# A change to a kernel

A Trainium2 kernel in Tile. Each change is traced through the code before it is run; then its result is given, and at the end why.

## The reference

~~~python
import numpy as np
def setup_inputs():
    n_experts, capacity, hidden, expert_hidden = 8, 256, 512, 2048
    return {
        "x": np.random.randn(n_experts, capacity, hidden).astype(np.float32),
        "w1": np.random.randn(n_experts, hidden, expert_hidden).astype(np.float32),
        "w2": np.random.randn(n_experts, expert_hidden, hidden).astype(np.float32),
        "b1": np.random.randn(n_experts, expert_hidden).astype(np.float32),
        "b2": np.random.randn(n_experts, hidden).astype(np.float32),
    }
def reference(x: np.ndarray, w1: np.ndarray, w2: np.ndarray,
              b1: np.ndarray, b2: np.ndarray) -> np.ndarray:
    h = np.matmul(x, w1) + b1[:, np.newaxis, :]
    h = np.maximum(h, 0)
    return (np.matmul(h, w2) + b2[:, np.newaxis, :]).astype(np.float32)
import numpy as _np_drawn
_drawn = setup_inputs
def setup_inputs():
    _np_drawn.random.seed(5911908)
    return _drawn()
~~~

## The kernel

This version passes the check below.

~~~python
from contextlib import ExitStack
import concourse.bass as bass
import concourse.tile as tile
from concourse import bass_utils, mybir
from concourse._compat import with_exitstack
@with_exitstack
def kernel_body(
    ctx: ExitStack,
    tc: tile.TileContext,
    x: bass.AP,
    w1: bass.AP,
    w2: bass.AP,
    b1: bass.AP,
    b2: bass.AP,
    out: bass.AP,
):
    nc = tc.nc
    fp32 = mybir.dt.float32
    fp16 = mybir.dt.float16
    relu = mybir.ActivationFunctionType.Relu
    PE = mybir.EngineType.PE
    E, T, H = x.shape
    M = w1.shape[2]
    P = 128
    nTB = T // P
    nKC = H // P
    nJ = M // P
    half = nJ // 2
    B = 32
    nB = P // B
    LAG = 3
    NW = 3
    NPH = 4
    GROUPS = {0: 4, 4: 2}
    HALVED = (E - 2, E - 1)
    X_LOADS = {2: 2, 4: 4}
    group_of = {first + i: (first, n) for first, n in GROUPS.items() for i in range(n)}
    def sbuf(name, shape, dtype):
        return ctx.enter_context(nc.sbuf_tensor(name, shape, dtype))
    def sem(name):
        return ctx.enter_context(nc.semaphore(name=name))
    ones1 = sbuf("ones1", [1, P], fp16)
    warm = sbuf("warm", [1, P], fp16)
    b2_sb = sbuf("b2_sb", [1, E * H], fp16)
    b1_rows = sbuf("b1_rows", [E * nB, M // nB], fp32)
    b1T = sbuf("b1T", [P, nJ * B + nB - 1], fp32)
    w1_sb = sbuf("w1_sb", [P, NW * nKC * M], fp16)
    w2_sb = sbuf("w2_sb", [P, NW * nJ * H], fp16)
    xT = sbuf("xT", [P, 2 * nKC * T], fp16)
    hT = sbuf("hT", [P, (LAG + 1) * nJ * T], fp16)
    x32 = [sbuf(f"x32_{e}", [P, nTB, H], fp32) for e in range(2)]
    x16 = {}
    for e in range(2):
        x16[e] = (sbuf(f"x_{e}", [P, nTB, H], fp16), 0, nTB)
    x_group = {}
    for first, n in X_LOADS.items():
        R = n * T // P
        x_group[first] = sbuf(f"x_{first}", [P, R, H], fp16)
        for i in range(n):
            x16[first + i] = (x_group[first], i * (P // n), R)
    results = {}
    for first, n in GROUPS.items():
        t = sbuf(f"out_{first}", [P, n * nTB, H], fp32)
        for i in range(n):
            results[first + i] = t
    results[E - 2], results[E - 1] = x32
    ph = ctx.enter_context(nc.psum_tensor("ph", [P, NPH, H], fp32))
    po = ctx.enter_context(nc.psum_tensor("po", [P, 2 * nTB * H], fp32))
    s_last = sem("last_stores")
    nc.vector.sem_inc(s_last, 16 * len(HALVED))
    section = ctx.enter_context(ExitStack())
    section.enter_context(tc.tile_critical(
        sync_engine=mybir.EngineType.SP, no_gpsimd_drain=True))
    landed = {}
    def load(engine, key, **kw):
        landed[key] = sem(f"d_{key}")
        engine.dma_start(**kw).then_inc(landed[key], 16)
    s_ones = sem("ones")
    s_self = sem("dve_self")
    s_b1 = sem("b1T")
    s_xT = sem("xT")
    s_ph = sem("ph")
    s_credit = sem("ph_free")
    s_po = sem("po")
    s_out = [sem(f"out{tb}") for tb in range(nTB)]
    s_go = sem("weights")
    for e in range(2):
        load(nc.sync, f"x{e}", out=x32[e][:], in_=x[e].rearrange("(p tb) h -> p tb h", tb=nTB))
    def load_x(first):
        n = X_LOADS[first]
        R = n * T // P
        load(nc.gpsimd, f"x{first}", out=x_group[first][:],
             in_=x[first : first + n].rearrange("e (p r) h -> (e p) r h", r=R))
    def load_w1(e):
        if e >= NW:
            nc.gpsimd.wait_ge(s_ph, nJ * (e - NW + 1))
        at = e % NW * nKC * M
        load(nc.gpsimd, f"w1_{e}",
             out=w1_sb[:, at : at + nKC * M].rearrange("p (kc m) -> p kc m", kc=nKC),
             in_=w1[e].rearrange("(p kc) m -> p kc m", kc=nKC))
    def load_w2(e):
        if e >= NW:
            nc.gpsimd.wait_ge(s_po, nTB * (e - NW + 1))
        dst = w2_sb[:, e % NW * nJ * H : (e % NW + 1) * nJ * H].rearrange("p (j h) -> p j h", j=nJ)
        src = w2[e].rearrange("(p j) h -> p j h", j=nJ)
        size = half if e in HALVED else nJ
        for lo in range(0, nJ, size):
            load(nc.gpsimd, f"w2_{e}_{lo}", out=dst[:, lo : lo + size], in_=src[:, lo : lo + size])
    def flush(first):
        n = GROUPS[first]
        for tb in range(nTB):
            nc.gpsimd.wait_ge(s_out[tb], first + n)
        load(nc.gpsimd, f"out{first}", in_=results[first][:],
             out=out[first : first + n].rearrange("e (p r) h -> (e p) r h", r=n * nTB))
    load_w1(0)
    load(nc.gpsimd, "b2", out=b2_sb[:],
         in_=b2.rearrange("e h -> (e h)").rearrange("(o f) -> o f", o=1))
    for s in range(1, E + LAG - 1):
        if s < E:
            if s in X_LOADS:
                load_x(s)
            load_w1(s)
        if s >= LAG:
            load_w2(s - LAG)
    load_w2(E - 1)
    tc.wait_critical_data_deps()
    for first in GROUPS:
        flush(first)
    nc.vector.sem_inc(s_last, -16 * len(HALVED))
    nc.vector.memset(ones1[:], 1.0).then_inc(s_ones, 1)
    nc.scalar.wait_ge(s_ones, 1)
    nc.scalar.activation(out=warm[:], in_=ones1[:], func=relu)
    load(nc.scalar, "b1", out=b1_rows[:], in_=b1.rearrange("e (b i) -> (e b) i", b=nB))
    def transposes(e):
        t, p0, R = x16[e]
        n = R // nTB
        if e >= 2:
            first = max(f for f in X_LOADS if f <= e)
            nc.vector.wait_ge(landed[f"x{first}"], 16)
            nc.vector.wait_ge(s_ph, nJ * (e - 1))
        mine = xT[:, e % 2 * nKC * T : (e % 2 + 1) * nKC * T].rearrange("p (kc t) -> p kc t", kc=nKC)
        last = None
        for g in range(T // R // B):
            src = t[p0 + B * g : p0 + B * (g + 1)]
            for b in range(nB):
                block = src[:, :, b * (H // nB) : (b + 1) * (H // nB)].rearrange(
                    "p (n tb) (i kc) -> p tb kc n i", tb=nTB, kc=nKC)
                dst = mine[b * B : (b + 1) * B].rearrange(
                    "p kc (tb g i n) -> p tb g kc n i", tb=nTB, i=B, n=n)
                if n == 1:
                    last = nc.vector.transpose(out=dst[:, :, g, :, 0, :], in_=block[:, :, :, 0, :])
                    continue
                for tb in range(nTB):
                    last = nc.vector.transpose(out=dst[:, tb, g], in_=block[:, tb])
        last.then_inc(s_xT, 1)
    def evict(e, tb):
        engine = nc.scalar if tb else nc.vector
        copy = nc.scalar.copy if tb else nc.vector.tensor_copy
        first, n = group_of.get(e, (e, 1))
        rows = P // n
        at = (e - first) * rows
        engine.wait_ge(s_po, nTB * e + tb + 1)
        for k in range(n):
            bank = (e % 2 * nTB + tb) * H
            last = copy(out=results[e][at : at + rows, k * nTB + tb, :],
                        in_=po[k * rows : (k + 1) * rows, bank : bank + H])
        last.then_inc(s_out[tb], 1)
    for e in range(2):
        nc.vector.wait_ge(landed[f"x{e}"], 16)
        nc.vector.tensor_copy(out=x16[e][0][:], in_=x32[e][:]).then_inc(s_self, 1)
        nc.vector.wait_ge(s_self, e + 1)
        if e == 0:
            transposes(e)
    nc.vector.wait_ge(landed["b1"], 16)
    for b in range(nB):
        last = nc.vector.transpose(
            out=b1T[b * B : (b + 1) * B, nB - 1 - b : nB - 1 - b + nJ * B],
            in_=b1_rows[:].rearrange("r (i j) -> r j i", j=nJ),
        )
    last.then_inc(s_b1, 1)
    for s in range(E + LAG):
        if s + 1 < E:
            transposes(s + 1)
        if s >= LAG:
            evict(s - LAG, 0)
    nc.scalar.wait_ge(s_b1, 1)
    for s in range(E + LAG):
        if s < E:
            split = group_of.get(s, (s, 1))[1]
            if s > LAG:
                nc.scalar.wait_ge(s_po, nTB * (s - LAG))
            for j in range(nJ):
                at = (s % (LAG + 1) * nJ + j) * T
                bias_at = j * B + s * nB + nB - 1
                nc.scalar.wait_ge(s_ph, nJ * s + j + 1)
                nc.scalar.activation(
                    out=hT[:, at : at + T].rearrange("p (tb k i) -> p tb k i", tb=nTB, k=split),
                    in_=ph[:, j % NPH, 0:T].rearrange("p (tb i k) -> p tb k i", tb=nTB, k=split),
                    func=relu,
                    bias=b1T[:, bias_at : bias_at + 1],
                    scale=1.0,
                ).then_inc(s_credit, 1)
        if s >= LAG:
            evict(s - LAG, 1)
    def go(key, n=1):
        nc.sync.wait_ge(landed[key], 16)
        nc.sync.sem_inc(s_go, n)
    def store(e, p0, p1, engine):
        dst = out[e].rearrange("(p r) h -> p r h", r=nTB)
        engine.dma_start(out=dst[p0:p1], in_=results[e][p0:p1]).then_inc(s_last, 16)
    for s in range(E + LAG):
        if s == 0:
            nc.sync.wait_ge(landed["b2"], 16)
        if s < E:
            nc.sync.wait_ge(s_xT, s + 1)
            go(f"w1_{s}")
        e = s - LAG
        if e >= 2:
            for tb in range(nTB):
                nc.sync.wait_ge(s_out[tb], e - 1)
        if e >= 0 and e not in HALVED:
            go(f"w2_{e}_0", 2)
        elif e == E - 2:
            go(f"w2_{e}_0")
            go(f"w2_{e}_{half}")
        elif e == E - 1:
            go(f"w2_{e}_0")
            for tb in range(nTB):
                nc.sync.wait_ge(s_out[tb], e)
            store(E - 2, 0, P, nc.sync)
            go(f"w2_{e}_{half}")
    for tb in range(nTB):
        nc.sync.wait_ge(s_out[tb], E)
    store(E - 1, 0, P, nc.sync)
    for first in GROUPS:
        nc.sync.wait_ge(landed[f"out{first}"], 16)
    nc.tensor.sem_inc(s_credit, NPH)
    nc.tensor.wait_ge(s_ones, 1)
    def take(s, n=1):
        nc.tensor.wait_ge(s, n).then_inc(s, -n)
    def at(value, most):
        return nc.tensor.snap(value.with_bounds(min_val=0, max_val=most))
    with nc.Fori(0, E + LAG, 1, engines=[PE]) as s:
        nc.tensor.wait_ge(s_credit, NPH)
        w_at = at(s % NW * (nKC * M), (NW - 1) * nKC * M)
        with nc.tensor.If(s < E):
            x_at = at((s & 1) * (nKC * T), nKC * T)
            take(s_go)
            with nc.Fori(w_at, w_at + nJ, half, engines=[PE]) as w_from:
                w_from = w_from.with_bounds(min_val=0, max_val=(NW - 1) * nKC * M + half)
                for j in range(half):
                    for kc in range(nKC):
                        last = nc.tensor.matmul(
                            ph[:, j % NPH, 0:T],
                            w1_sb[:, bass.ds(w_from + (kc * M + j), P, nJ)],
                            xT[:, bass.ds(x_at + kc * T, T)],
                            start=(kc == 0),
                            stop=(kc == nKC - 1),
                        )
                        if kc == 0:
                            last.wait_op(s_credit, j + 1, "sem-ge")
                    last.then_inc(s_ph, 1)
                nc.tensor.sem_inc(s_credit, -half)
        with nc.tensor.If(s >= LAG):
            b_at = at((s - LAG) * H, (E - 1) * H)
            h_at = at(((s + 1) & LAG) * (nJ * T), LAG * nJ * T)
            p_at = at(((s + 1) & 1) * (nTB * H), nTB * H)
            for lo in range(0, nJ, half):
                take(s_go)
                with nc.Fori(h_at, h_at + T, P, engines=[PE]) as h_from:
                    h_from = h_from.with_bounds(min_val=0, max_val=LAG * nJ * T + T - P)
                    o_at = at(p_at + (h_from & P) * (H // P), (2 * nTB - 1) * H)
                    bank = po[:, bass.ds(o_at, H)]
                    if lo == 0:
                        nc.tensor.matmul(bank, ones1[:], b2_sb[:, bass.ds(b_at, H)],
                                         start=True, stop=False)
                    for j in range(lo, lo + half):
                        last = nc.tensor.matmul(
                            bank,
                            hT[:, bass.ds(h_from + j * T, P)],
                            w2_sb[:, bass.ds(w_at + j * H, H)],
                            start=False,
                            stop=(j == nJ - 1),
                        )
                    if lo:
                        last.then_inc(s_po, 1)
    section.close()
    nc.sync.wait_ge(s_last, 16 * len(HALVED))
_INS = ['x', 'w1', 'w2', 'b1', 'b2']
_OUTS = [((8, 256, 512), 'float32')]
def kernel(**inputs):
    import numpy as _np
    import concourse.bacc as _bacc
    import concourse.tile as _tile
    from concourse import mybir as _mybir
    from concourse.bass_utils import run_bass_kernel_spmd as _run
    nc = _bacc.Bacc("TRN2", target_bir_lowering=False, num_devices=1)
    arrays, args = {}, []
    for name in _INS:
        a = _np.ascontiguousarray(inputs[name])
        if a.dtype.kind in "iu":
            a = a.astype(_np.int64)
        arrays[f"in_{name}_dram"] = a
        args.append(nc.dram_tensor(f"in_{name}_dram", a.shape, _mybir.dt.from_np(a.dtype), kind="ExternalInput").ap())
    for i, (shape, dtype) in enumerate(_OUTS):
        dt = _mybir.dt.from_np(_np.dtype(dtype))
        args.append(nc.dram_tensor(f"out_{i}_dram", shape, dt, kind="ExternalOutput").ap())
    with _tile.TileContext(nc) as tc:
        kernel_body(tc, *args)
    r = _run(nc, [arrays], core_ids=[0])
    got = tuple(r.results[0][f"out_{i}_dram"] for i in range(len(_OUTS)))
    return got[0]
~~~

## The check

Each version is built for the chip and then run in the instruction-level simulator with its race detector on. The run must end, and the outputs must be finite and agree with the reference within bounds. A version can fail by a data race, a semaphore race, a deadlock, NaN or inf, wrong values, a read of memory that it has not written, or a refusal by the build. The simulator fills memory that was never written with NaN and refuses most reads of bytes that still belong to an earlier tile. Tile gives a tile its slot at its first write; tiles of one tag take their slots in the order in which the code first writes them, while other ready work may be reordered; a deadlock over slots is found when the kernel is built.

## Change 1, to the kernel above

~~~diff
--- before.py
+++ after.py
@@ -66,26 +66,58 @@
     results[E - 2], results[E - 1] = x32
     ph = ctx.enter_context(nc.psum_tensor("ph", [P, NPH, H], fp32))
     po = ctx.enter_context(nc.psum_tensor("po", [P, 2 * nTB * H], fp32))
-    s_last = sem("last_stores")
-    nc.vector.sem_inc(s_last, 16 * len(HALVED))
-    section = ctx.enter_context(ExitStack())
-    section.enter_context(tc.tile_critical(
-        sync_engine=mybir.EngineType.SP, no_gpsimd_drain=True))
     landed = {}
     def load(engine, key, **kw):
         landed[key] = sem(f"d_{key}")
         engine.dma_start(**kw).then_inc(landed[key], 16)
-    s_ones = sem("ones")
-    s_self = sem("dve_self")
-    s_b1 = sem("b1T")
     s_xT = sem("xT")
     s_ph = sem("ph")
     s_credit = sem("ph_free")
     s_po = sem("po")
     s_out = [sem(f"out{tb}") for tb in range(nTB)]
     s_go = sem("weights")
+    s_last = sem("last_stores")
+    nc.vector.sem_inc(s_last, 16 * len(HALVED))
+    def transposes(e):
+        t, p0, R = x16[e]
+        n = R // nTB
+        if e >= 2:
+            first = max(f for f in X_LOADS if f <= e)
+            nc.vector.wait_ge(landed[f"x{first}"], 16)
+            nc.vector.wait_ge(s_ph, nJ * (e - 1))
+        mine = xT[:, e % 2 * nKC * T : (e % 2 + 1) * nKC * T].rearrange("p (kc t) -> p kc t", kc=nKC)
+        last = None
+        for g in range(T // R // B):
+            src = t[p0 + B * g : p0 + B * (g + 1)]
+            for b in range(nB):
+                block = src[:, :, b * (H // nB) : (b + 1) * (H // nB)].rearrange(
+                    "p (n tb) (i kc) -> p tb kc n i", tb=nTB, kc=nKC)
+                dst = mine[b * B : (b + 1) * B].rearrange(
+                    "p kc (tb g i n) -> p tb g kc n i", tb=nTB, i=B, n=n)
+                if n == 1:
+                    last = nc.vector.transpose(out=dst[:, :, g, :, 0, :], in_=block[:, :, :, 0, :])
+                    continue
+                for tb in range(nTB):
+                    last = nc.vector.transpose(out=dst[:, tb, g], in_=block[:, tb])
+        return last
+    nc.vector.memset(ones1[:], 1.0)
+    tc.keep_in_program_order(nc.scalar.activation(out=warm[:], in_=ones1[:], func=relu))
+    tc.keep_in_program_order(nc.scalar.dma_start(
+        out=b1_rows[:], in_=b1.rearrange("e (b i) -> (e b) i", b=nB)))
     for e in range(2):
-        load(nc.sync, f"x{e}", out=x32[e][:], in_=x[e].rearrange("(p tb) h -> p tb h", tb=nTB))
+        nc.sync.dma_start(out=x32[e][:], in_=x[e].rearrange("(p tb) h -> p tb h", tb=nTB))
+    for e in range(2):
+        nc.vector.tensor_copy(out=x16[e][0][:], in_=x32[e][:])
+        if e == 0:
+            transposes(e)
+    for b in range(nB):
+        nc.vector.transpose(
+            out=b1T[b * B : (b + 1) * B, nB - 1 - b : nB - 1 - b + nJ * B],
+            in_=b1_rows[:].rearrange("r (i j) -> r j i", j=nJ),
+        )
+    section = ctx.enter_context(ExitStack())
+    section.enter_context(tc.tile_critical(
+        sync_engine=mybir.EngineType.SP, no_gpsimd_drain=True))
     def load_x(first):
         n = X_LOADS[first]
         R = n * T // P
@@ -127,32 +159,7 @@
     for first in GROUPS:
         flush(first)
     nc.vector.sem_inc(s_last, -16 * len(HALVED))
-    nc.vector.memset(ones1[:], 1.0).then_inc(s_ones, 1)
-    nc.scalar.wait_ge(s_ones, 1)
-    nc.scalar.activation(out=warm[:], in_=ones1[:], func=relu)
-    load(nc.scalar, "b1", out=b1_rows[:], in_=b1.rearrange("e (b i) -> (e b) i", b=nB))
-    def transposes(e):
-        t, p0, R = x16[e]
-        n = R // nTB
-        if e >= 2:
-            first = max(f for f in X_LOADS if f <= e)
-            nc.vector.wait_ge(landed[f"x{first}"], 16)
-            nc.vector.wait_ge(s_ph, nJ * (e - 1))
-        mine = xT[:, e % 2 * nKC * T : (e % 2 + 1) * nKC * T].rearrange("p (kc t) -> p kc t", kc=nKC)
-        last = None
-        for g in range(T // R // B):
-            src = t[p0 + B * g : p0 + B * (g + 1)]
-            for b in range(nB):
-                block = src[:, :, b * (H // nB) : (b + 1) * (H // nB)].rearrange(
-                    "p (n tb) (i kc) -> p tb kc n i", tb=nTB, kc=nKC)
-                dst = mine[b * B : (b + 1) * B].rearrange(
-                    "p kc (tb g i n) -> p tb g kc n i", tb=nTB, i=B, n=n)
-                if n == 1:
-                    last = nc.vector.transpose(out=dst[:, :, g, :, 0, :], in_=block[:, :, :, 0, :])
-                    continue
-                for tb in range(nTB):
-                    last = nc.vector.transpose(out=dst[:, tb, g], in_=block[:, tb])
-        last.then_inc(s_xT, 1)
+    nc.vector.sem_inc(s_xT, 1)
     def evict(e, tb):
         engine = nc.scalar if tb else nc.vector
         copy = nc.scalar.copy if tb else nc.vector.tensor_copy
@@ -165,25 +172,11 @@
             last = copy(out=results[e][at : at + rows, k * nTB + tb, :],
                         in_=po[k * rows : (k + 1) * rows, bank : bank + H])
         last.then_inc(s_out[tb], 1)
-    for e in range(2):
-        nc.vector.wait_ge(landed[f"x{e}"], 16)
-        nc.vector.tensor_copy(out=x16[e][0][:], in_=x32[e][:]).then_inc(s_self, 1)
-        nc.vector.wait_ge(s_self, e + 1)
-        if e == 0:
-            transposes(e)
-    nc.vector.wait_ge(landed["b1"], 16)
-    for b in range(nB):
-        last = nc.vector.transpose(
-            out=b1T[b * B : (b + 1) * B, nB - 1 - b : nB - 1 - b + nJ * B],
-            in_=b1_rows[:].rearrange("r (i j) -> r j i", j=nJ),
-        )
-    last.then_inc(s_b1, 1)
     for s in range(E + LAG):
         if s + 1 < E:
-            transposes(s + 1)
+            transposes(s + 1).then_inc(s_xT, 1)
         if s >= LAG:
             evict(s - LAG, 0)
-    nc.scalar.wait_ge(s_b1, 1)
     for s in range(E + LAG):
         if s < E:
             split = group_of.get(s, (s, 1))[1]
@@ -235,7 +228,6 @@
     for first in GROUPS:
         nc.sync.wait_ge(landed[f"out{first}"], 16)
     nc.tensor.sem_inc(s_credit, NPH)
-    nc.tensor.wait_ge(s_ones, 1)
     def take(s, n=1):
         nc.tensor.wait_ge(s, n).then_inc(s, -n)
     def at(value, most):
@@ -285,6 +277,7 @@
                     if lo:
                         last.then_inc(s_po, 1)
     section.close()
+    tc.no_sync_barrier()
     nc.sync.wait_ge(s_last, 16 * len(HALVED))
 _INS = ['x', 'w1', 'w2', 'b1', 'b2']
 _OUTS = [((8, 256, 512), 'float32')]
~~~

### Trace

1. The diff, hunk by hunk.
- Hunk 1: `s_ones`, `s_self`, `s_b1` are removed. `transposes` moves up and returns `last`. The `ones1` memset, the `warm` activation, the `b1_rows` load, both `x32` loads, both casts to `x16`, `transposes(0)` into `xT` half 0 and the four `b1T` transposes now stand before `tile_critical`, with no manual semaphores. `tc.keep_in_program_order` wraps two ScalarE instructions.
- Hunk 2: the old block after `flush` goes; a bare `nc.vector.sem_inc(s_xT, 1)` follows the `s_last` decrement.
- Hunk 3: the waits on `d_x0`, `d_x1`, `s_self`, `d_b1`, `s_b1` go; `then_inc(s_xT, 1)` is attached by the caller.
- Hunk 4: `nc.tensor.wait_ge(s_ones, 1)` goes.
- Hunk 5: `tc.no_sync_barrier()` is added before the final `s_last` wait.

2. Removed waits and the pair each one guarded.
- `s_ones`: memset to `warm` read (ScalarE), memset to bias matmul (TensorE).
- `d_x0`, `d_x1`: DMA into `x32[e]` to cast.
- `s_self`: cast to transposes, both on VectorE.
- `d_b1`: DMA into `b1_rows` to the `b1T` transposes.
- `s_b1`: `b1T` writes to the activation bias read.
- `s_xT` first increment: `transposes(0)` to expert 0 matmuls.

3. Pairs with both ends outside the section. Memset to `warm`, `x32[e]` DMA to cast, cast 0 to `transposes(0)`, `b1_rows` DMA to `b1T` transposes. All are traced under `tc` outside `tile_critical`, where Tile records read-after-write from the access history and emits the waits. Each reader is written after its writer: `dma_start(out=x32[e])` precedes `tensor_copy(... in_=x32[e][:])`, which precedes `transposes(e)`. With `e == 0` the branch `if e >= 2` is skipped, so no lookup of `landed["x0"]` occurs; inside, `transposes(1)` skips it too, and `first` is 2 or 4 afterwards, both keys made by `load_x`.

4. The four `b1T` writes. Block b writes partitions 32b..32b+31, columns 3-b to 3-b+512, inside 515 columns. Partitions are disjoint, so reordering among them changes nothing. Bias column `j*32 + s*4 + 3` runs from 3 to 511; block 3 covers 0..511 and block 0 covers 3..514. Every bias read lands on written bytes once the writes are complete.

5. Pairs that cross into the section. Writers outside: `ones1`, `x16[1]`, `xT` half 0, `b1T`; the casts also read `x32`, which `evict` overwrites for experts 6 and 7. Question: does anything order the readers inside? The candidate is `tc.wait_critical_data_deps()`. Its body is not printed and the Trainium skill does not say what it emits. Its position is printed: before it stand only the GpSimd loads into `w1_sb`, `b2_sb`, `x_group`, `w2_sb`, none of which the moved block touches. Every instruction of the section that touches the moved buffers is written after it: `transposes(1)` to `transposes(7)`, the activations, `evict`, the stores, the matmuls. The moved block therefore supplies exactly the outside producers that this line names.

6. Can that line close a cycle? GpSimd reaches it only after `load_w1(3)` waits `s_ph >= 16` and `load_w2(7)` waits `s_po >= 10`, which need TensorE running. If all engines met at that line, the passing code would have stopped there as well, since the same GpSimd waits stood before it; so it is no rendezvous with GpSimd. The new waits point at instructions outside the section, which depend on nothing inside. After the line GpSimd runs `flush(0)` (`s_out >= 4`) and `flush(4)` (`s_out >= 6`), long after the moved block ends. No cycle appears.

7. `s_xT` counts. VectorE order: bare increment (value 1), then trip s=0 `transposes(1)` gives 2, s=3 `transposes(4)` gives 5, s=6 `transposes(7)` gives 8. SyncE waits `s_xT >= s + 1`: 1 at s=0, 5 at s=4, 8 at s=7. Total 8 against a last wait of 8. All increments come from one queue, so value k+1 still belongs to expert k.

8. Is the bare increment a completion signal for `transposes(0)`? The Trainium skill, "PSUM — Partial Sum Buffer", warns that a sequencer increment can fire once earlier instructions are dispatched, not finished. So `sem_inc(s_xT, 1)` alone proves nothing about `xT` half 0. Two printed facts weaken the suspicion. `transposes(0)` lies outside the section, so TensorE's read of `xT` is a dependency of the section on outside work. And the increment, SyncE's `go("w1_0")` and TensorE's `take(s_go)` all stand after `tc.wait_critical_data_deps()`. The increment only keeps the count aligned; the ordering rests on the section's dependency on that outside work.

9. Same-engine pair: cast 1 writes `x16[1]`, and `transposes(1)` is VectorE's first engine instruction in the section. The Trainium skill, "VectorE: DVE Perf Modes", states that a same-engine read after a write is unsafe without a semaphore. The removed `s_self >= 2` covered it. Now it crosses the section edge as in step 5, and is covered if the wait applies to VectorE's own earlier writes.

10. Write after read inside. `transposes(2)` overwrites `xT` half 0 after `s_ph >= 16`, that is, after all expert 0 matmuls that read `xT`; `transposes(7)` waits 96. These lines moved unchanged. `evict(6, tb)` writes `x32[0]` after `s_po >= 13 + tb`, a chain through matmuls that read transposed data made from both casts. Ordered.

11. ScalarE bias read. The first activation waits `s_ph >= 1`, raised by a matmul that follows `s_go`, which follows `s_xT >= 1`. The `b1T` transposes precede that increment in program text but carry no manual signal; again the crossing wait of step 5 decides it. `ones1` is first read by TensorE at s=3, after `s_xT >= 4`, whose last three increments sit on VectorE engine instructions queued behind the memset.

12. `s_last`. The +32 stood before the section already; only unrelated work now lies between. The -32 is inside, after the crossing wait. Stores add 16 each: `store(6)` follows `s_out >= 7` and `store(7)` follows `s_out >= 8`; `s_out[0]` is raised by VectorE after its -32. Sequence 32, 0, 16, 32. The final wait is on SyncE after both stores are issued, so the early 32 cannot meet it. `tc.no_sync_barrier()` stands between the section and that wait; it adds no access to memory, and its body is not printed.

13. Legality and space. No shape, dtype or engine changes: the `x32` and `b1_rows` loads are fp32 to fp32 on SyncE and ScalarE, which need no cast. Five semaphores fewer, no new buffers, no PSUM change. `keep_in_program_order` receives the instruction objects; `warm` has no reader.

14. Weighing. No fault is certain on any schedule: counts match (step 7), no cycle forms (step 6), all reads of the moved buffers have writers earlier in the text. The possible faults rank thus: a data race on `xT` half 0 or `x16[1]` at the section edge, then a builder refusal of manual semaphore use or of the two new calls. The riskiest new access is TensorE's first read of `xT[:, ds(x_at + kc * T, T)]` behind a bare increment; what closes it is the section's dependency on outside work (step 8). The forecast is that the version passes.

Verdict before the run: it passes the check (chance of passing: 72 in 100).

### Result

The version passed the check.

## Why change 1 passed

A near version failed with a semaphore race:

~~~text
SemaphoreRace: The program ends on core 0 but no engine of the core is ordered after these semaphore increments. Wait for each on core 0 before the program ends (a plain Pool drain also waits for Pool's own DMAs):
  semaphore $107 last_stores: SP (I-594) (incremented it to 16), SP (I-599) (incremented it to 32)
~~~

From that version to this one:

~~~diff
--- before.py
+++ after.py
@@ -278,4 +278,5 @@
                         last.then_inc(s_po, 1)
     section.close()
+    tc.no_sync_barrier()
     nc.sync.wait_ge(s_last, 16 * len(HALVED))
 _INS = ['x', 'w1', 'w2', 'b1', 'b2']
~~~

The weakest place is the last line, `nc.sync.wait_ge(s_last, 16 * len(HALVED))`. `s_last` runs 32, 0, 16, 32, so a wait for 32 is already met by `nc.vector.sem_inc(s_last, 16 * len(HALVED))` ahead of the section. It guards the stores only if SyncE runs it after them.

The deciding rule comes from the message: some engine of the core must be ordered after each increment by a DMA, such as the two stores, before the program ends. The near version, lacking only `tc.no_sync_barrier()`, broke it. `last_stores` was raised by SP (I-594) to 16 and SP (I-599) to 32, likely `store(E - 2, 0, P, nc.sync)` and `store(E - 1, 0, P, nc.sync)`, and no engine was ordered after them.

The likely mechanism is that the wait stands outside `tile_critical` and touches no tensor, and Tile may reorder ready work. The section now depends on the moved loads, casts and transposes, so the wait was likely placed ahead of it and met by the early 32. The barrier keeps it behind the stores. Its body is not printed; the two runs show its effect.

The original kernel has the same wait without a barrier. There no data work preceded the section, which likely kept it first.

The Trainium skill, "DMA: Bandwidth & Descriptors", states that only the full increment means the data has landed. Behaviour on the chip: not run.

The trace in hindsight. The forecast was right, partly by a wrong cause. Step 12 met the deciding place but closed it on text order: "after both stores are issued, so the early 32 cannot meet it". The near version has the same order of stores and wait, and failed; `tc.no_sync_barrier()` supplies the order. Step 14 counted that call as a refusal risk and named `xT` as riskiest.

Step 13 is false: "Five semaphores fewer". Six go: `s_ones`, `s_self`, `s_b1`, `d_x0`, `d_x1`, `d_b1`.

Steps 5, 6, 8, 9 and 11 rested on the unprinted body of `tc.wait_critical_data_deps()`. The result settles, for the simulator only, that no race was found on `xT`, `x16[1]`, `b1T` or `ones1`, and that the build accepts both new calls.

To carry over. When work is moved out of a `tile_critical` section to stand ahead of it, check each manual wait written after the section. If an increment before the section already meets its value, look for the line that holds the wait behind the section, because text order does not.
